# A change to a kernel

A Trainium2 kernel in raw Bass. Each change is traced through the code before it is run; then its result is given, and at the end why.

## The inputs

From the reference program:

~~~python
D_MODEL = 1024
BATCH = 1
SEQ = 512
DEPTH = 1
MIX_WIDTH = D_MODEL
DIFF_WIDTH = MIX_WIDTH // 2
RET_WIDTH = MIX_WIDTH - DIFF_WIDTH
N_DIFF_HEADS = 4
DIFF_V_DIM = DIFF_WIDTH // N_DIFF_HEADS
DIFF_QK_DIM = DIFF_V_DIM // 2
N_RET_HEADS = 4
RET_V_DIM = RET_WIDTH // N_RET_HEADS
RET_QK_DIM = RET_V_DIM // 2
DIFF_QK_COLS = N_DIFF_HEADS * 2 * DIFF_QK_DIM
RET_QK_COLS = N_RET_HEADS * RET_QK_DIM
SPLIT_SIZES = (DIFF_QK_COLS, DIFF_QK_COLS, DIFF_WIDTH, RET_QK_COLS, RET_QK_COLS, RET_WIDTH, RET_WIDTH)
SPLIT_POINTS = (512, 1024, 1536, 1792, 2048, 2560)
IN_COLS = 3072
ROPE_THETA = 500000.0
ROPE_FRACTION = 4
RET_THETA = 10000.0
Q_BLOCK = 128
RET_CHUNK = 128
N_KEYS = 128
N_EXPERTS = N_KEYS * N_KEYS
PEER_HEADS = 8
PEER_TOPK = 16
PEER_KEY_DIM = 256
PEER_TOKEN_BLOCK = 128
EPS = 1e-6
RWKV_HEAD = 64
D_RWKV = D_MODEL // 2
N_RWKV_HEADS = D_RWKV // RWKV_HEAD
DECAY_LORA = 64
AAA_LORA = 64
GATE_LORA = 160
LN_X_EPS = 64e-5
D_CONV = D_MODEL // 2
CONV_WIDTH = 3
def setup_inputs(seed=0):
    out = dict(first_inputs(seed))
    for name, value in second_inputs(seed + 1).items():
        if name != "x":
            out[name + "_2"] = value
    return out
def setup_inputs(seed=0):
    import zlib
    import numpy as np
    out = dict(_drawn_inputs(seed))
    spreads = {}
    factors = {'diff_lambda': 3.791,
     'ret_norm_g': 2.721,
     'b_gate_2': 8.0,
     'w_lora_w_2': 8.0,
     'a0_2': 5.353,
     'k_k_2': 3.568,
     'k_a_2': 3.192,
     'ln_x_w_2': 4.117,
     'ln_x_b_2': 8.0,
     'norm_xattn_2': 8.0,
     'norm_mem_2': 7.927,
     'norm_mlp_2': 6.406}
    for name, (base, spread) in spreads.items():
        noise = np.random.default_rng([zlib.crc32(name.encode()), seed]).standard_normal(out[name].shape)
        drawn = base * np.exp(spread * noise) if base else spread * noise
        out[name] = __import__('jax').numpy.asarray(drawn.astype(out[name].dtype))
    for name, factor in factors.items():
        out[name] = (out[name] * factor).astype(out[name].dtype)
    return out
~~~

## The kernel

This version passes the check below. Parts that the changes do not touch are left out, as marked.

~~~python
import math
import concourse.bass as bass
from concourse import mybir
# ... lines 4 to 9 stand in the diff
AX = mybir.AxisListType
P = 128
T = 512
TT = T // P
D = 1024
C = D // P
# ... lines 16 to 25 left out
PEER_HEADS = 8
TOPK = 16
LOWEST = -3.0e38
LISTS = 2 * PEER_HEADS
PICKS = PEER_HEADS * TOPK
# ... lines 31 to 42 left out
UP_DENSE = 2 * C
# ... lines 44 to 46 left out
H = T // 2
# ... lines 48 to 61 left out
        self.sem = ctx.enter_context(nc.semaphore(name))
# ... lines 63 to 65 left out
class Weights:
    AHEAD = 2
    def __init__(self, ctx, nc, sources, orders):
        self.nc = nc
        self.orders = orders
        self.raw = ctx.enter_context(nc.sbuf_tensor("weights_raw", [P, RING, UNIT], F32))
        self.hi = [ctx.enter_context(nc.sbuf_tensor(f"weights_hi{k}", [P, C, P], F32R)) for k in range(RING)]
        self.lo = [ctx.enter_context(nc.sbuf_tensor(f"weights_lo{k}", [P, C, P], F32R)) for k in range(RING)]
        self.loaded = [Signal(ctx, nc, f"weights_loaded{k}") for k in range(RING)]
        self.hi_ready = Signal(ctx, nc, "weights_hi_ready")
        self.lo_ready = Signal(ctx, nc, "weights_lo_ready")
# ... lines 77 to 79 left out
        self.u0 = 0
# ... lines 81 to 94 left out
    def load(self, sp, k, slot, dram, index, free=True):
        if free:
            sp.wait_ge(self.lo_ready.sem, k + (self.u0 + 1 - RING))
# ... lines 98 to 102 left out
    def load_stage(self, sp, n):
        first, last = self.u0 + RING, min(self.u0 + RING + n, self.total)
        v = first
        while v < last:
            dram, index = self.source(v)
            run = min(last - v, self.in_sequence(v))
            if run >= 2 * RING:
                with sp.Fori(0, run // RING) as i:
# ... lines 111 to 117 left out
    def hi_step(self, act, loop, k, per):
# ... lines 119 to 122 left out
        self.nc.scalar.activation(self.hi[slot][:, :, :], self.raw[:, slot, :].rearrange("p (c n) -> p c n", c=C),
                                  ACT.Copy).then_inc(self.hi_ready.sem, 1)
    def lo_step(self, eng, loop, k, per):
        slot = (self.u0 + k) % RING
        eng.wait_ge(self.hi_ready.sem, self.u0 + k + 1 if loop is None else loop * per + (self.u0 + k + 1))
        eng.tensor_tensor(self.lo[slot][:, :, :], self.raw[:, slot, :].rearrange("p (c n) -> p c n", c=C),
                                     self.hi[slot][:, :, :].bitcast(F32), ALU.subtract).then_inc(self.lo_ready.sem, 1)
    def lo_part(self, eng, loop, k, per, part, parts):
        slot = (self.u0 + k) % RING
        chunks = slice(part * C // parts, (part + 1) * C // parts)
        if part == 0:
            eng.wait_ge(self.hi_ready.sem, loop * per + (self.u0 + k + 1))
        ins = eng.tensor_tensor(self.lo[slot][:, chunks, :], self.raw[:, slot, :].rearrange("p (c n) -> p c n", c=C)[:, chunks, :],
                                self.hi[slot][:, chunks, :].bitcast(F32), ALU.subtract)
        if part == parts - 1:
            ins.then_inc(self.lo_ready.sem, 1)
    def multiply_chunk(self, pe, loop, k, per, out, acts, c):
        slot = (self.u0 + k) % RING
        if c == 0:
            pe.wait_ge(self.lo_ready.sem, loop * per + (self.u0 + k + 1))
        for n, (w, a) in enumerate(((self.hi, acts[0]), (self.hi, acts[1]), (self.lo, acts[0]))):
            mm = self.nc.tensor.matmul(out, w[slot][:, c, :], a[:, c, :], start=c == 0 and n == 0, stop=c == C - 1 and n == 2)
        return mm
    def multiply(self, pe, loop, k, per, out, acts, first=True, last=True, chunks=range(C), tokens=T, before_chunk=None):
        slot = (self.u0 + k) % RING
        pe.wait_ge(self.lo_ready.sem, self.u0 + k + 1 if loop is None else loop * per + (self.u0 + k + 1))
        hi, lo = acts
        n = 0
        for j, c in enumerate(chunks):
            if before_chunk:
                before_chunk(c)
            for w, a in ((self.hi, hi), (self.hi, lo), (self.lo, hi)):
                n += 1
                mm = self.nc.tensor.matmul(out, w[slot][:, c, :], a[:, j, 0:tokens],
                                           start=first and n == 1, stop=last and n == 3 * len(chunks))
        return mm
def build_program(nc, aps, out_t, stop=99):
# ... lines 160 to 171 left out
    with ctx:
# ... lines 173 to 176 left out
        def sb(name, shape, dt=F32, c=None, side="left"):
            name = fresh(name)
            return (c or ctx).enter_context(nc.sbuf_tensor(name, shape, dt, side=side))
        def sig(name):
            return Signal(ctx, nc, name)
        weights = Weights(ctx, nc, units, {names.index("u_conv"): CONV_ORDER, names.index("u_merge"): MERGE_ORDER})
# ... lines 183 to 187 left out
        psum = ctx.enter_context(nc.psum_tensor("psum", [P, 8, T], F32))
# ... lines 189 to 214 left out
        class Norm:
# ... lines 216 to 234 left out
            def lo_step(self, dve, c):
                self.there(dve, c)
                dve.wait_ge(pre_hi.sem, pre_hi.at(self.parts_before + c + 1))
                nc.vector.scalar_tensor_tensor(self.lo[:, c, :], self.src[:, c, 0:self.width], gains[:, self.gain, c:c + 1],
                                               self.hi[:, c, :].bitcast(F32), ALU.mult, ALU.subtract).then_inc(pre_lo.sem, 1)
# ... lines 240 to 270 left out
        class Parts:
# ... lines 272 to 275 left out
            def scalar_hi(self, act):
                for c, src, gain, other in self.parts:
                    if other is not None:
                        act.wait_ge(part_product.sem, part_product.at([part[0] for part in self.times].index(c) + 1))
                    nc.scalar.activation(self.hi[:, c, :], src, ACT.Copy, scale=gain).then_inc(pre_hi.sem, 1)
                for hi, lo, src in self.more:
                    nc.scalar.activation(hi, src, ACT.Copy).then_inc(pre_hi.sem, 1)
            def scalar_rstd(self, act):
                pass
            def vector(self, dve):
                for c, src, gain, other in self.times:
                    nc.vector.tensor_tensor(src, src, other, ALU.mult).then_inc(part_product.sem, 1)
                for n, (c, src, gain, other) in enumerate(self.parts):
                    dve.wait_ge(pre_hi.sem, pre_hi.at(n + 1))
                    nc.vector.scalar_tensor_tensor(self.lo[:, c, :], src, gain, self.hi[:, c, :].bitcast(F32),
                                                   ALU.mult, ALU.subtract).then_inc(pre_lo.sem, 1)
                for n, (hi, lo, src) in enumerate(self.more):
                    dve.wait_ge(pre_hi.sem, pre_hi.at(len(self.parts) + n + 1))
                    nc.vector.tensor_tensor(lo, src, hi.bitcast(F32), ALU.subtract).then_inc(pre_lo.sem, 1)
# ... lines 295 to 307 left out
        def linear(n, acts, evacuate, engine, tokens=T, prologue=False, norm=None, parts=None, more=(), before=None, then=None, along=None):
# ... lines 309 to 316 left out
            with ExitStack() as local, nc.Block() as block:
# ... lines 318 to 329 left out
                def evac(eng, loop, k):
                    eng.wait_ge(w.unit_done.sem, w.done(k) if loop is None else loop * RING + w.done(k))
                    evacuate(loop, k, psum[:, bank(k), 0:tokens]).then_inc(out_free.sem, 1)
# ... lines 333 to 392 left out
                def _(pe):
                    def chunk_there(c):
                        pre.chunk_there(pe, c)
                    def product(loop, k, before_chunk=None):
                        pe.wait_ge(out_free.sem, base + k + 1 if loop is None else loop * RING + (base + k + 1))
                        w.multiply(pe, loop, k, RING, psum[:, bank(k), 0:tokens], acts,
                                   tokens=tokens, before_chunk=before_chunk).then_inc(w.unit_done.sem, 1)
# ... lines 400 to 423 left out
        def scaled(dst, tokens=T):
            return lambda loop, k, bank: nc.vector.tensor_tensor(dst(at(loop, k)), bank, rstd[:, 0:tokens], ALU.mult)
# ... lines 426 to 470 left out
        def head_norm(src, average, eps, center, floor=None, products=None, finish=None, split_to=None):
            with ExitStack() as local, nc.Block() as block:
# ... lines 473 to 485 left out
                def _(act):
# ... lines 487 to 502 left out
                    if split_to:
                        for j in range(4):
                            act.wait_ge(gn_out.sem, gn_out.at(j + 1))
                            nc.scalar.activation(split_to[1][:, j, :], src[:, j, :], ACT.Copy, scale=split_to[0]).then_inc(split_hi_ready.sem, 1)
                @block.vector
                def _(dve):
                    if center:
                        for j in range(4):
                            dve.wait_ge(gn_mean.sem, gn_mean.at(j + 1))
                            nc.vector.tensor_tensor(src[:, j, :], src[:, j, :], psum[:, j, :], ALU.subtract).then_inc(gn_centred.sem, 1)
# ... lines 513 to 521 left out
                    if split_to:
                        for j in range(4):
                            dve.wait_ge(split_hi_ready.sem, split_hi_ready.at(j + 1))
                            nc.vector.scalar_tensor_tensor(split_to[2][:, j, :], src[:, j, :], split_to[0], split_to[1][:, j, :].bitcast(F32),
                                                           ALU.mult, ALU.subtract)
# ... lines 527 to 549 left out
        rest_read, gated = sig("later_projection_read"), sig("ret_gate_ready")
        average_set = sig("average_set")
        scale = DIFF_QK ** -0.5
# ... lines 553 to 568 left out
        with ExitStack() as local, nc.Block() as block:
# ... lines 570 to 584 left out
            local.close()
            mix_stack.close()
            acts_stack = ExitStack()
            ctx.enter_context(acts_stack)
            next_hi = sb("act_hi", [P, C, T], F32R, acts_stack)
# ... lines 590 to 596 stand in the diff
            queries = sb("queries", [P, LISTS, T], F32, peer_local)
            keys = sb("keys", [P, LISTS, P], F32, peer_local)
            keys_loaded = sig("keys_loaded")
            QUERY = REST + C
            free0 = out_free.base + RING
# ... lines 602 to 604 left out
            def _(sp):
# ... lines 606 to 615 left out
                sp.dma_start(iota[:, :], iota_in).then_inc(keys_loaded.sem, 16)
# ... lines 617 to 620 left out
            def _(pe):
# ... lines 622 to 629 left out
                def scores(it):
# ... lines 631 to 633 left out
                    for m in range(2):
                        rows = slice(64 * m, 64 * m + 64)
# ... lines 636 to 660 left out
                def ret_scores(it):
                    pair, kt = divmod(it, TT)
                    if it >= 2:
                        pe.wait_ge(ret_decayed.sem, 2 * (it - 1))
                    for g in range(2):
                        rows = slice(64 * g, 64 * g + 64)
                        nc.tensor.matmul(psum[:, 2 * (it % 2) + g, :], proj[rows, RK + pair, kt * P:(kt + 1) * P], proj[rows, RQ + pair, :],
# ... lines 668 to 723 left out
                for it in range(pair_steps):
                    pair, kt = divmod(it, TT)
                    if it == TT:
                        pe.wait_ge(gn_log.sem, gn_log.at(HEADS))
                    for g in range(2):
                        h = 2 * pair + g
# ... lines 730 to 771 left out
            def _(act):
# ... lines 773 to 791 left out
                def ret_copy(h):
                    act.wait_ge(ret_mixed.sem, 2 * TT * (h // 2) + 2 * (TT - 1) + h % 2 + 1)
                    nc.scalar.activation(ret_out[:, h, :], psum[:, BANK[h], :], ACT.Copy).then_inc(mixed_read.sem, 1)
# ... lines 795 to 803 left out
                def ret_hi(h):
                    act.wait_ge(part_product.sem, part_product.at(h + 1))
                    nc.scalar.activation(mix_hi[:, HEADS + h, :], ret_out[:, h, :], ACT.Copy, scale=gain_r[:, h:h + 1]).then_inc(split_hi_ready.sem, 1)
                for j in range(TURNS):
                    split(j)
                    act.wait_ge(v_turned.sem, j + 1)
                    nc.scalar.activation(proj[:, DV + j, :], psum[:, 4 + j % 2, :], ACT.Copy).then_inc(v_copied.sem, 1)
# ... lines 811 to 817 left out
                for it in range(steps):
# ... lines 819 to 822 left out
                    if it in TURN_AT:
                        j = TURN_AT.index(it)
                        act.wait_ge(v_turned.sem, TURNS + j + 1)
                        nc.scalar.activation(proj[:, RV + j, :], psum[:, 5, :], ACT.Copy).then_inc(v_copied.sem, 1)
# ... lines 827 to 829 left out
                    nc.scalar.activation(amap_t[:, h % 2, :, q * P:(q + 1) * P], psum[:, 4, :].rearrange("p (k q) -> p k q", k=TT),
                                         ACT.Copy).then_inc(turned_read.sem, 1)
# ... lines 832 to 834 left out
                    if q == TT - 1:
                        act.wait_ge(mixed.sem, h + 1)
                        nc.scalar.activation(diff_out[:, h, :], psum[:, 5, :], ACT.Copy).then_inc(mixed_read.sem, 1)
# ... lines 838 to 850 left out
                for j in range(HEADS):
                    act.wait_ge(gn_out.sem, gn_out.at(j + 1))
                    nc.scalar.activation(mix_hi[:, j, :], diff_out[:, j, :], ACT.Copy, scale=gain_d).then_inc(split_hi_ready.sem, 1)
# ... lines 854 to 856 left out
                for h in range(HEADS):
                    nc.scalar.activation(proj[:, RG + h, :], proj[:, RG + h, :], ACT.Silu).then_inc(gated.sem, 1)
# ... lines 859 to 870 left out
                def x_hi(c):
                    slab_read(act, c)
                    nc.scalar.activation(next_hi[:, c, :], x[:, c, :], ACT.Copy, scale=gains[:, 1, c:c + 1]).then_inc(pre_hi.sem, 1)
# ... lines 874 to 898 left out
            def _(dve):
# ... lines 900 to 942 left out
                nc.vector.tensor_tensor(neg_lam, small[:, 3:4], small[:, 2:3], ALU.subtract).then_inc(lam_step.sem, 1)
# ... lines 944 to 973 left out
                def centre(j):
                    dve.wait_ge(gn_mean.sem, gn_mean.at(j + 1))
                    nc.vector.tensor_tensor(ret_out[:, j, :], ret_out[:, j, :], psum[:, BANK[j], :], ALU.subtract).then_inc(gn_centred.sem, 1)
                def diff_lo(j):
                    dve.wait_ge(split_hi_ready.sem, split_hi_ready.at(j + 1))
                    nc.vector.scalar_tensor_tensor(mix_lo[:, j, :], diff_out[:, j, :], gain_d, mix_hi[:, j, :].bitcast(F32),
                                                   ALU.mult, ALU.subtract).then_inc(pre_lo.sem, 1)
# ... lines 981 to 983 left out
                def ret_gate(h):
                    dve.wait_ge(gn_out.sem, gn_out.at(HEADS + h + 1))
                    dve.wait_ge(gated.sem, h + 1)
                    nc.vector.tensor_tensor(ret_out[:, h, :], ret_out[:, h, :], proj[:, RG + h, :], ALU.mult).then_inc(part_product.sem, 1)
                def ret_lo(h):
                    dve.wait_ge(split_hi_ready.sem, split_hi_ready.at(HEADS + h + 1))
                    nc.vector.scalar_tensor_tensor(mix_lo[:, HEADS + h, :], ret_out[:, h, :], gain_r[:, h:h + 1], mix_hi[:, HEADS + h, :].bitcast(F32),
                                                   ALU.mult, ALU.subtract).then_inc(pre_lo.sem, 1)
                for it in range(pair_steps):
                    pair, kt = divmod(it, TT)
                    for g in range(2):
                        h = 2 * pair + g
# ... lines 996 to 1007 left out
                    if it == TT - 1:
                        for k in range(2):
                            w.lo_step(dve, None, REST + k + w.AHEAD, None)
# ... lines 1011 to 1027 left out
                def x_lo(c):
                    dve.wait_ge(pre_hi.sem, pre_hi.at(c + 1))
                    nc.vector.scalar_tensor_tensor(next_lo[:, c, :], x[:, c, :], gains[:, 1, c:c + 1], next_hi[:, c, :].bitcast(F32),
                                                   ALU.mult, ALU.subtract).then_inc(pre_lo.sem, 1)
                    add_squares(x_squares, x_sums, c, 4)
                for k in range(C):
                    dve.wait_ge(w.unit_done.sem, w.done(REST + k))
                    nc.vector.tensor_tensor(x[:, k, :], x[:, k, :], psum[:, k, :], ALU.add).then_inc(out_free.sem, 1)
                    w.lo_step(dve, None, REST + RING + k, None)
# ... lines 1037 to 1040 left out
                for k in range(LISTS):
                    dve.wait_ge(w.unit_done.sem, w.done(QUERY + k))
                    nc.vector.tensor_tensor(queries[:, k, :], psum[:, k % RING, :], rstd[:, :], ALU.mult).then_inc(out_free.sem, 1)
                    if k < LISTS - w.AHEAD:
                        w.lo_step(dve, None, QUERY + RING + k, None)
# ... lines 1046 to 1059 left out
        class Ups:
# ... lines 1061 to 1072 left out
            def copy(self, act, loop, k, per):
# ... lines 1074 to 1076 left out
                nc.scalar.activation(self.buffer[:, k % 2, :], psum[:, self.bank + k % 2, :], ACT.Copy).then_inc(up_copied.sem, 1)
# ... lines 1078 to 1087 left out
        gate_exp, picks_turned, picks_copied = sig("gate_exp_ready"), sig("picks_transposed"), sig("picks_copied")
# ... lines 1089 to 1091 left out
        local = peer_local
# ... lines 1093 to 1100 left out
        place = sb("best_places", [P, PICKS], U32, local)
        place_a = sb("best_first", [P, PICKS], U32, local)
        place_b = sb("best_second", [P, PICKS], U32, local)
        places = sb("best_places_f32", [P, 2, PICKS], F32, local)
        hot = sb("place_one_hot", [P, 2, PICKS, TOPK], F32, local)
# ... lines 1106 to 1115 stand in the diff
        ctx.enter_context(group_stack)
# ... lines 1117 to 1122 stand in the diff
        LOOP_UNITS = UP_DENSE * LOOP_TOKENS // T
        def turn_before(tile):
            return UP_TILE - (1 if tile == TT - 1 else 0)
# ... lines 1126 to 1133 stand in the diff
            def by_keys(eng, side):
                hot_h = hot[:, side, :, :].rearrange("p (h k) a -> p h k a", h=PEER_HEADS)
                keys_h = top_f[:, side::2, :].unsqueeze(2).to_broadcast([P, PEER_HEADS, TOPK, TOPK])
                return eng.tensor_tensor(hot_h, hot_h, keys_h, ALU.mult)
            @block.sync
            def _(sp):
# ... lines 1140 to 1143 left out
                sp.wait_ge(picks_copied.sem, TT)
# ... lines 1145 to 1149 left out
                with sp.Fori(0, T // LOOP_TOKENS) as i:
                    for u in range(LOOP_UNITS):
                        weights.load(sp, i * LOOP_UNITS + (u + RING), (weights.u0 + u) % RING, dram, i * LOOP_UNITS + (index + u + RING))
                        dense_ups.store(sp, i, u, LOOP_UNITS)
                        if (u + 1) * C % GSTEPS == 0:
                            half = u * C // GSTEPS
                            sp.wait_ge(dense_copied.sem, i * LOOP_STEPS + ((u + 1) * C + 2))
# ... lines 1157 to 1164 left out
            def _(pe):
# ... lines 1166 to 1174 left out
                def turn_picks(tile):
                    pe.wait_ge(choose.sem, CHOOSE_STEPS * (tile + 1))
                    if tile:
                        pe.wait_ge(picks_copied.sem, tile)
# ... lines 1179 to 1191 left out
                weights.u0 += TT * UP_TILE
                pe.sem_inc(dense_copied.sem, 2)
                pe.sem_inc(dense_ready.sem, HOTS)
                with pe.Fori(0, T // LOOP_TOKENS) as i:
                    for u in range(LOOP_UNITS):
# ... lines 1197 to 1208 stand in the diff
                for k in tail:
                    dense_ups.product(pe, k)
                weights.u0 -= TT * UP_TILE
            @block.scalar
            def _(act):
                def copy_scores(tile):
# ... lines 1215 to 1217 left out
                    nc.scalar.activation(scores_sb[:, tile % 2, :, :], psum[:, 0:4, :].rearrange("p b (l n) -> p (b l) n", n=P),
                                         ACT.Copy).then_inc(list_copied.sem, 1)
# ... lines 1220 to 1226 left out
                for tile in range(TT):
                    up_steps(range(tile * UP_TILE, tile * UP_TILE + 1))
                    if tile + 1 < TT:
                        copy_scores(tile + 1)
                    up_steps(range(tile * UP_TILE + 1, tile * UP_TILE + UP_EXP))
                    act.wait_ge(choose.sem, CHOOSE_STEPS * tile + 1)
# ... lines 1233 to 1240 stand in the diff
                act.sem_inc(gates_stored[1].sem, 16)
                with act.Fori(0, T // LOOP_TOKENS) as i:
                    for u in range(LOOP_UNITS):
                        half = u * C // GSTEPS
                        if u * C % GSTEPS == 0:
                            act.wait_ge(gates_stored[half].sem, i * 16 + 16)
                        weights.hi_step(act, i, u + weights.AHEAD, LOOP_UNITS)
                        for c in range(C):
# ... lines 1249 to 1255 stand in the diff
                    dense_ups.copy(act, None, k, None)
                weights.u0 -= TT * UP_TILE
            @block.gpsimd
            def _(pool):
                for tile in range(TT):
                    for k in range(tile * UP_TILE, (tile + 1) * UP_TILE):
                        if k == tile * UP_TILE + UP_EXP:
                            pool.wait_ge(first_j.sem, tile + 1)
# ... lines 1264 to 1286 stand in the diff
                    s = scores_sb[:, tile % 2, :, :]
                    for l in range(LISTS):
                        nc.vector.max(top_s[:, l, 0:8], s[:, l, :]).then_inc(top.sem, 1)
                    for l in range(LISTS):
                        dve.wait_ge(top.sem, n0 + l + 1)
# ... lines 1292 to 1302 left out
                    nc.vector.tensor_tensor(pairs, top_s[:, 0::2, :].unsqueeze(3).to_broadcast([P, PEER_HEADS, TOPK, TOPK]),
                                            top_s[:, 1::2, :].unsqueeze(2).to_broadcast([P, PEER_HEADS, TOPK, TOPK]), ALU.add).then_inc(top.sem, 1)
# ... lines 1305 to 1319 left out
                    gates = picks[:, 2, :].rearrange("p (h k) -> p h k", h=PEER_HEADS)
                    if tile:
                        dve.wait_ge(picks_turned.sem, tile)
                    nc.vector.tensor_tensor(gates, best[:, :, :], best[:, :, 0:1].to_broadcast([P, PEER_HEADS, TOPK]), ALU.subtract).then_inc(choose.sem, 1)
# ... lines 1324 to 1331 left out
                    for side, one_hots in ((1, first_j), (0, choose)):
                        nc.vector.tensor_tensor(hot[:, side, :, :], iota[:, 0:TOPK].unsqueeze(1).to_broadcast([P, PICKS, TOPK]),
                                                places[:, side, :].unsqueeze(2).to_broadcast([P, PICKS, TOPK]), ALU.is_equal).then_inc(one_hots.sem, 1)
# ... lines 1335 to 1337 left out
                    nc.vector.tensor_reduce(picks[:, 0, :], hot[:, 0, :, :], AX.X, ALU.add).then_inc(choose.sem, 1)
                    dve.wait_ge(second.sem, tile + 1)
                    nc.vector.tensor_reduce(picks[:, 1, :], hot[:, 1, :, :], AX.X, ALU.add).then_inc(choose.sem, 1)
                    dve.wait_ge(gate_exp.sem, tile + 1)
                    nc.vector.tensor_reduce(gate_sum[:, 0, :], gates, AX.X, ALU.add).then_inc(choose.sem, 1)
                    dve.wait_ge(choose.sem, m0 + 10)
                    nc.vector.reciprocal(gate_sum[:, 1, :], gate_sum[:, 0, :]).then_inc(gate_inv.sem, 1)
# ... lines 1345 to 1370 stand in the diff
        peer_stack.close()
        activated = sig("ffn_activated")
        read = sig("ffn_up_scaled")
        gated, ffn_hi, ffn_lo = sig("ffn_gated"), sig("ffn_hi_ready"), sig("ffn_lo_ready")
        gates_loaded = sig("gates_loaded")
        started = [False]
        def gates_of(g):
            return gates_dram[:, :, bass.ds(g * (C * GT), C * GT)].rearrange("b i n -> i b n")
# ... lines 1379 to 1386 left out
        def fast_tiles(stack, side):
            return (sb("token_sums_hi", [P, Q, 4, H], F32R, stack, side), sb("token_sums_lo", [P, Q, 4, H], F32R, stack, side),
                    sb("weight_sums_hi", [P, 3, Q, P], F32R, stack, side), sb("weight_sums_lo", [P, 3, Q, P], F32R, stack, side),
                    sb("weight_sums", [P, 4, Q, P], F32, stack, side))
        def feed_forward(groups, acts, function, gates, h_hi, h_lo, raw_act, raw_gated, tiles, gate_tile=None, first_group=0, following=None, preceding=None, final=None):
            w = weights
            u0, base, per = w.u0, out_free.base, 2 * C
            a0, g0, h0, r0 = activated.base, gated.base, ffn_lo.base, read.base
# ... lines 1395 to 1418 left out
            with nc.Block() as block:
                @block.sync
                def _(sp):
                    if preceding:
                        preceding.sync(sp)
                    if gates and not first_group:
                        sp.dma_start(gate_tile[:, :, :], gates_of(0)).then_inc(gates_loaded.sem, 16)
                    dram, index = w.source(u0)
                    with sp.Fori(0, groups - 1) as i:
                        for k in range(per):
                            w.load(sp, i * per + (k + RING), (u0 + k) % RING, dram, i * per + (index + k + RING))
                            if gates and k == per - RING - 1:
                                sp.wait_ge(gated.sem, i * C + (g0 + C))
# ... lines 1432 to 1449 left out
                def _(pe):
# ... lines 1451 to 1474 left out
                    def unit_part(slot, e):
                        return lambda q: (w.hi[slot][:, 2 * q + e, :], w.lo[slot][:, 2 * q + e, :])
                    def weight_sum(s):
                        return lambda q: (s_hi[:, s - 2, q, :], s_lo[:, s - 2, q, :])
                    def block_of(e, half):
                        tokens = slice(half * H, (half + 1) * H)
                        return lambda q: (h_hi[:, 2 * q + e, tokens], h_lo[:, 2 * q + e, tokens])
# ... lines 1482 to 1504 left out
                    def p3(i, p):
                        unit_ready(pe, w.lo_ready, i, units_of(p)[0])
                        product(beside(p, 1), weight_sum(4), block_of(1, 1), stop=True).then_inc(fast_product.sem, 1)
                    def p7(i, p):
                        unit_ready(pe, w.lo_ready, i, units_of(p)[1])
# ... lines 1510 to 1557 left out
                def _(act):
# ... lines 1559 to 1561 left out
                    def inner_hi_step(i, k):
                        act.wait_ge(gated.sem, i * C + (g0 + k + 1))
                        nc.scalar.activation(h_hi[:, k, :], raw(k), ACT.Copy).then_inc(ffn_hi.sem, 1)
                    def tokens_hi(i, q):
                        after(act, t_summed, TOKEN_SUMS, i, q, 4)
                        nc.scalar.activation(t_hi[:, q, :, :], raw_pair(q).rearrange("p a (h t) -> p (a h) t", h=2), ACT.Copy).then_inc(t_hi_ready.sem, 1)
                    def s1_hi(i, p):
# ... lines 1569 to 1571 left out
                        nc.scalar.activation(halves(w.hi[slot])[:, :, 0, :], s_raw[:, 0, :, :], ACT.Copy).then_inc(s_hi_ready.sem, 1)
                    def a22_hi(i, p):
# ... lines 1574 to 1576 left out
                        nc.scalar.activation(halves(w.hi[slot])[:, :, 1, :], raw_halves(slot)[:, :, 1, :], ACT.Copy).then_inc(w.hi_ready.sem, 1)
                    def sum_hi(i, p, s, product):
# ... lines 1579 to 1584 left out
                        nc.scalar.activation(s_hi[:, s - 2, :, :], s_raw[:, s - 1, :, :], ACT.Copy).then_inc(s_hi_ready.sem, 1)
# ... lines 1586 to 1653 left out
                def _(dve):
# ... lines 1655 to 1657 left out
                    def gate(i, k):
# ... lines 1659 to 1665 left out
                        nc.vector.tensor_tensor(one, one, other, ALU.mult).then_inc(gated.sem, 1)
                    def inner_lo_step(i, k):
                        dve.wait_ge(ffn_hi.sem, i * C + (g0 + k + 1))
                        nc.vector.tensor_tensor(h_lo[:, k, :], raw(k), h_hi[:, k, :].bitcast(F32), ALU.subtract).then_inc(ffn_lo.sem, 1)
                    def token_sums(i, q):
                        pair = raw_pair(q)
                        upper, lower = (pair[:, n, :].rearrange("p (h t) -> p h t", h=2) for n in range(2))
                        dve.wait_ge(ffn_lo.sem, i * C + (h0 + 2 * q + 2))
                        nc.vector.tensor_tensor(upper, pair[:, :, H:T], upper, ALU.subtract).then_inc(t_summed.sem, 1)
                        after(dve, t_summed, TOKEN_SUMS, i, q, 1)
                        nc.vector.tensor_tensor(lower[:, 1, :], lower[:, 1, :], upper[:, 0, :], ALU.subtract).then_inc(t_summed.sem, 1)
                        after(dve, t_summed, TOKEN_SUMS, i, q, 2)
                        nc.vector.tensor_tensor(lower[:, 0, :], lower[:, 0, :], lower[:, 1, :], ALU.subtract).then_inc(t_summed.sem, 1)
                    def tokens_lo(i, q):
                        dve.wait_ge(t_hi_ready.sem, i * Q + (t_hi_ready.base + q + 1))
                        nc.vector.tensor_tensor(t_lo[:, q, :, :], raw_pair(q).rearrange("p a (h t) -> p (a h) t", h=2),
                                                t_hi[:, q, :, :].bitcast(F32), ALU.subtract).then_inc(t_lo_ready.sem, 1)
# ... lines 1683 to 1686 left out
                    def sum_2(i, p):
                        after(dve, s_first, FIRST_SUMS, i, p, 1)
                        a11 = raw_halves(slots_of(p)[0])[:, :, 0, :]
                        nc.vector.tensor_tensor(s_raw[:, 1, :, :], s_raw[:, 0, :, :], a11, ALU.subtract).then_inc(s_first.sem, 1)
                    def sum_3(i, p):
                        a11, a21 = (raw_halves(slot)[:, :, 0, :] for slot in slots_of(p))
                        nc.vector.tensor_tensor(s_raw[:, 2, :, :], a11, a21, ALU.subtract).then_inc(s_summed.sem, 1)
                    def sum_4(i, p):
                        after(dve, s_first, FIRST_SUMS, i, p, 2)
                        a12 = raw_halves(slots_of(p)[0])[:, :, 1, :]
                        nc.vector.tensor_tensor(s_raw[:, 3, :, :], a12, s_raw[:, 1, :, :], ALU.subtract).then_inc(s_summed.sem, 1)
                    def a1_lo(i, p):
                        k, slot = units_of(p)[0], slots_of(p)[0]
                        unit_ready(dve, w.hi_ready, i, k)
                        nc.vector.tensor_tensor(w.lo[slot][:, :, :], w.raw[:, slot, :].rearrange("p (c n) -> p c n", c=C),
                                                w.hi[slot][:, :, :].bitcast(F32), ALU.subtract).then_inc(fast_lo.sem, 1)
# ... lines 1703 to 2175 left out
        with ExitStack() as local, nc.Block() as block:
# ... lines 2177 to 2192 left out
            def _(pe):
# ... lines 2194 to 2201 left out
                def lora_products(first):
                    for tile in range(first, first + 2):
                        tokens, j = slice(1 + tile * P, 1 + (tile + 1) * P), tile
# ... lines 2205 to 2317 left out
            def _(dve):
# ... lines 2319 to 2323 left out
                def k_steps(first):
                    pair = range(first, first + 2)
# ... lines 2326 to 2440 left out
        with ExitStack() as local, nc.Block() as block:
# ... lines 2442 to 2483 left out
            def _(pe):
# ... lines 2485 to 2497 left out
                def pair(c, n):
# ... lines 2499 to 2809 left out
        with ExitStack() as local, nc.Block() as block:
# ... lines 2811 to 2817 left out
            def _(pe):
                def act_there(c):
                    pe.wait_ge(pre_lo.sem, pre_lo.at(c + 1))
                def gates(u):
# ... lines 2822 to 2931 left out
        class Tail:
# ... lines 2933 to 2965 left out
            def lo_step(self, dve, unit):
                weights.lo_step(dve, None, unit - self.UNITS, None)
            def multiply(self, pe, unit, out, acts, chunks=range(C), first=True, last=True, more=False, tokens=T, before_chunk=None):
                hi, lo = (a[:, chunks[0]:chunks[-1] + 1, :] for a in acts)
                mm = weights.multiply(pe, None, unit - self.UNITS, None, out, (hi, lo), first=first, last=last, chunks=chunks,
                                      tokens=tokens, before_chunk=before_chunk)
# ... lines 2972 to 3416 left out
~~~

## The check

Each version is built for the chip and then run in the instruction-level simulator with its race detector on. The run must end, and the outputs must be finite and agree with the reference within bounds. A version can fail by a data race, a semaphore race, a deadlock, NaN or inf, wrong values, a read of memory that it has not written, or a refusal by the build. The simulator fills memory that was never written with NaN and refuses most reads of bytes that still belong to an earlier tile. The race detector takes semaphore waits and drains, with what follows from them, as order. Queue order serves between TensorE's matmuls and transposes, except in the row-tile case below; on another engine it does not order a compute instruction's write after an earlier compute instruction's read, whatever the distance. It also counts as data races, when nothing orders them, two engines on one PSUM bank and 32-partition quadrant, reads included; two matmuls from different row tiles of one tiling mode into one bank and quadrant; and two Pool instructions in which different Q7 cores both read or both write the same 16 partitions, the cores being counted from each operand's start partition. A wait on an engine's compute instruction covers its earlier compute instructions. Most reads of SBUF or PSUM bytes last written under another tensor's name are refused, padding included.

## Change 1, to the kernel above

~~~diff
--- before.py
+++ after.py
@@ -4,6 +4,7 @@
 from contextlib import ExitStack
 F32 = mybir.dt.float32
 F32R = mybir.dt.float32r
+F16 = mybir.dt.float16
 U32 = mybir.dt.uint32
 ALU = mybir.AluOpType
 ACT = mybir.ActivationFunctionType
@@ -590,7 +591,10 @@
             next_lo = sb("act_lo", [P, C, T], F32R, acts_stack)
             peer_stack = ExitStack()
             ctx.enter_context(peer_stack)
-            picks_t = sb("picks_t", [P, 3, T], F32, peer_stack)
+            keys_of_picks = sb("keys_of_picks", [P, 2, T], F16, peer_stack)
+            gates_t = sb("scaled_gates", [P, T], F32, peer_stack)
+            gates_hi = sb("scaled_gates_hi", [P, T], F16, peer_stack)
+            gates_lo = sb("scaled_gates_lo", [P, T], F16, peer_stack)
             iota = sb("iota", [P, P], F32, peer_stack)
             up_buffer = sb("up_products", [P, 2, T], F32, peer_stack)
             peer_local = ExitStack()
@@ -1106,10 +1110,9 @@
         picks = sb("picks", [P, 3, PICKS], F32, local)
         gate_sum = sb("gate_sum", [P, 2, PEER_HEADS], F32, local)
         peer_local.close()
-        hot1_ready, hot2_ready, dense_ready, dense_copied = (sig(n) for n in ("first_one_hots_ready", "gated_one_hots_ready", "dense_gates_ready", "dense_gates_copied"))
-        iota_placed = sig("iota_in_psum")
-        places_of_keys = psum[:, 7, 0:P]
-        hot2_raw, hot2_gated = sig("odd_second_one_hots_ready"), sig("odd_second_one_hots_gated")
+        hot1_ready, hot2_ready, dense_ready, dense_copied = (sig(n) for n in ("first_one_hots_ready", "second_one_hots_gated_hi", "dense_gates_ready", "dense_gates_copied"))
+        tables_ready = sig("gate_tables_ready")
+        hot2_raw, hot2_gated = sig("second_one_hots_ready"), sig("second_one_hots_gated_lo")
         gates_stored = [sig(f"gates_stored{k}") for k in range(2)]
         ups_loaded = sig("up_group_loaded")
         group_stack = ExitStack()
@@ -1117,6 +1120,8 @@
         group = sb("up_group", [P, C, T], F32, group_stack, "right")
         QUAD = 4
         HOTS = 4
+        OCT = 2 * QUAD
+        GATE_SCALE = 2.0 ** 15
         GSTEPS = GT // QUAD
         LOOP_TOKENS = 2 * GT
         LOOP_STEPS = LOOP_TOKENS // QUAD
@@ -1126,8 +1131,10 @@
         def load_ups(sp, g):
             sp.dma_start(group[:, :, :], ups_dram[bass.ds(g * C, C)].rearrange("c p t -> p c t")).then_inc(ups_loaded.sem, 16)
         with ExitStack() as local, nc.Block() as block:
-            hot1 = [sb("hot1", [P, QUAD, P], F32, local) for _ in range(HOTS)]
-            hot2 = [sb("hot2", [P, QUAD, P], F32, local) for _ in range(HOTS)]
+            hot1 = [sb("hot1", [P, QUAD, P, 2], F16, local) for _ in range(HOTS // 2)]
+            hot2_hi = [sb("hot2_hi", [P, QUAD, P, 2], F16, local) for _ in range(HOTS // 2)]
+            hot2_lo = [sb("hot2_lo", [P, QUAD, P, 2], F16, local) for _ in range(HOTS // 2)]
+            key_pairs = sb("key_pairs", [P, P, 2], F16, local)
             stage = sb("gates_stage", [P, 2, N_KEYS, GT], F32, local)
             tail = range(UP_DENSE, UP_DENSE + UP_TAIL)
             ups, dense_ups = Ups(TT * UP_TILE, 5, up_buffer), Ups(UP_DENSE + UP_TAIL, 5, up_buffer)
@@ -1197,12 +1204,15 @@
                         dense_ups.free_bank(pe, i, u, LOOP_UNITS)
                         for c in range(C):
                             n, k = u * C + c, c % 2
-                            pe.wait_ge(hot1_ready.sem, i * LOOP_STEPS + (n + 1))
-                            gated_hots = hot2_gated if k else hot2_ready
-                            pe.wait_ge(gated_hots.sem, i * (LOOP_STEPS // 2) + (n // 2 + 1))
+                            if k == 0:
+                                for s in (hot1_ready, hot2_ready, hot2_gated):
+                                    pe.wait_ge(s.sem, i * (LOOP_STEPS // 2) + (n // 2 + 1))
                             pe.wait_ge(dense_copied.sem, i * LOOP_STEPS + (n + 1))
                             for t in range(QUAD):
-                                mm = nc.tensor.matmul(psum[:, k, t * P:(t + 1) * P], hot1[c % HOTS][:, t, :], hot2[c % HOTS][:, t, :], start=True, stop=True)
+                                pair, side = (k * QUAD + t) // 2, t % 2
+                                first = hot1[n // 2 % 2][:, pair, :, side]
+                                nc.tensor.matmul(psum[:, k, t * P:(t + 1) * P], first, hot2_hi[n // 2 % 2][:, pair, :, side], start=True, stop=False)
+                                mm = nc.tensor.matmul(psum[:, k, t * P:(t + 1) * P], first, hot2_lo[n // 2 % 2][:, pair, :, side], start=False, stop=True)
                             mm.then_inc(dense_ready.sem, 1)
                             mm = weights.multiply_chunk(pe, i, u, LOOP_UNITS, psum[:, dense_ups.bank + u % 2, :], (act_hi, act_lo), c)
                         mm.then_inc(weights.unit_done.sem, 1)
@@ -1233,8 +1243,10 @@
                     nc.scalar.activation(picks[:, 2, :], picks[:, 2, :], ACT.Exp).then_inc(gate_exp.sem, 1)
                     up_steps(range(tile * UP_TILE + UP_EXP, tile * UP_TILE + turn_before(tile)))
                     act.wait_ge(picks_turned.sem, tile + 1)
-                    nc.scalar.activation(picks_t[:, :, tile * P:(tile + 1) * P], psum[:, 4, 0:3 * P].rearrange("p (r t) -> p r t", r=3),
-                                         ACT.Copy).then_inc(picks_copied.sem, 1)
+                    tokens = slice(tile * P, (tile + 1) * P)
+                    nc.scalar.activation(keys_of_picks[:, :, tokens], psum[:, 4, 0:2 * P].rearrange("p (r t) -> p r t", r=2), ACT.Copy)
+                    nc.scalar.activation(gates_t[:, tokens], psum[:, 4, 2 * P:3 * P], ACT.Copy, scale=GATE_SCALE)
+                    nc.scalar.activation(gates_hi[:, tokens], psum[:, 4, 2 * P:3 * P], ACT.Copy, scale=GATE_SCALE).then_inc(picks_copied.sem, 1)
                     up_steps(range(tile * UP_TILE + turn_before(tile), (tile + 1) * UP_TILE))
                 weights.u0 += TT * UP_TILE
                 act.sem_inc(gates_stored[0].sem, 16)
@@ -1249,7 +1261,8 @@
                             n = u * C + c
                             act.wait_ge(dense_ready.sem, i * LOOP_STEPS + (n + HOTS + 1))
                             nc.scalar.activation(stage[:, half, :, n % GSTEPS * QUAD:(n % GSTEPS + 1) * QUAD],
-                                                 psum[:, c % 2, :].rearrange("p (t j) -> p j t", t=QUAD), ACT.Copy).then_inc(dense_copied.sem, 1)
+                                                 psum[:, c % 2, :].rearrange("p (t j) -> p j t", t=QUAD), ACT.Copy,
+                                                 scale=1.0 / GATE_SCALE).then_inc(dense_copied.sem, 1)
                         dense_ups.copy(act, i, u, LOOP_UNITS)
                 for k in tail:
                     weights.hi_step(act, None, k + weights.AHEAD, None)
@@ -1264,23 +1277,12 @@
                             by_keys(nc.gpsimd, 1).then_inc(second.sem, 1)
                         weights.lo_step(pool, None, k + weights.AHEAD, None)
                 weights.u0 += TT * UP_TILE
-                with pool.Fori(0, T // LOOP_TOKENS) as i:
-                    for n in range(LOOP_STEPS):
-                        if n % C in (2, 4, 6):
-                            weights.lo_part(pool, i, n // C + weights.AHEAD, LOOP_UNITS, n % C // 2 - 1, 3)
-                        if n % 2:
-                            pool.wait_ge(hot2_raw.sem, i * (LOOP_STEPS // 2) + (n // 2 + 1))
-                            hot = hot2[n % HOTS]
-                            nc.gpsimd.tensor_tensor(hot[:, :, :], hot[:, :, :],
-                                                    picks_t[:, 2, bass.ds(i * LOOP_TOKENS + n * QUAD, QUAD)].unsqueeze(2).to_broadcast([P, QUAD, P]),
-                                                    ALU.mult).then_inc(hot2_gated.sem, 1)
                 for k in tail:
                     weights.lo_step(pool, None, k + weights.AHEAD, None)
                 weights.u0 -= TT * UP_TILE
             @block.vector
             def _(dve):
                 dve.wait_ge(keys_loaded.sem, 32)
-                nc.vector.tensor_copy(places_of_keys, iota[:, :]).then_inc(iota_placed.sem, 1)
                 for tile in range(TT):
                     n0 = TOP_STEPS * tile
                     dve.wait_ge(list_copied.sem, tile + 1)
@@ -1345,26 +1347,30 @@
                     dve.wait_ge(gate_inv.sem, tile + 1)
                     nc.vector.tensor_tensor(gates, gates, gate_sum[:, 1, :].unsqueeze(2).to_broadcast([P, PEER_HEADS, TOPK]), ALU.mult).then_inc(choose.sem, 1)
                 weights.u0 += TT * UP_TILE
-                dve.wait_ge(iota_placed.sem, 1)
                 dve.wait_ge(picks_copied.sem, TT)
-                def one_hots(hot, r, i, n):
-                    return nc.vector.tensor_tensor(hot[:, :, :], places_of_keys.unsqueeze(1).to_broadcast([P, QUAD, P]),
-                                                   picks_t[:, r, bass.ds(i * LOOP_TOKENS + n * QUAD, QUAD)].unsqueeze(2).to_broadcast([P, QUAD, P]),
-                                                   ALU.is_equal)
-                def gated_one_hots(hot, i, n):
-                    for t in range(QUAD):
-                        token = i * LOOP_TOKENS + (n * QUAD + t)
-                        ins = nc.vector.tensor_scalar(hot[:, t, :], places_of_keys, picks_t[:, 1, bass.ds(token, 1)], picks_t[:, 2, bass.ds(token, 1)],
-                                                      ALU.is_equal, ALU.mult)
-                    return ins
+                nc.vector.tensor_copy(key_pairs[:, :, :], iota[:, :].unsqueeze(2).to_broadcast([P, P, 2])).then_inc(tables_ready.sem, 1)
+                nc.vector.tensor_tensor(gates_lo[:, :], gates_t[:, :], gates_hi[:, :], ALU.subtract).then_inc(tables_ready.sem, 1)
+                dve.wait_ge(tables_ready.sem, 2)
+                def by_pair(values):
+                    return values.rearrange("p (q e) -> p q e", e=2).unsqueeze(2).to_broadcast([P, QUAD, P, 2])
+                def tokens_of(i, m):
+                    return bass.ds(i * LOOP_TOKENS + m * OCT, OCT)
+                def one_hots(hot, r, i, m):
+                    return nc.vector.tensor_tensor(hot[:, :, :, :], key_pairs[:, :, :].unsqueeze(1).to_broadcast([P, QUAD, P, 2]),
+                                                   by_pair(keys_of_picks[:, r, tokens_of(i, m)]), ALU.is_equal)
+                def gated(out, hot, gates, i, m):
+                    return nc.vector.tensor_tensor(out[:, :, :, :], hot[:, :, :, :], by_pair(gates[:, tokens_of(i, m)]), ALU.mult)
                 with dve.Fori(0, T // LOOP_TOKENS) as i:
-                    for n in range(LOOP_STEPS):
-                        dve.wait_ge(dense_ready.sem, i * LOOP_STEPS + (n + 1))
-                        one_hots(hot1[n % HOTS], 0, i, n).then_inc(hot1_ready.sem, 1)
-                        if n % 2:
-                            one_hots(hot2[n % HOTS], 1, i, n).then_inc(hot2_raw.sem, 1)
-                        else:
-                            gated_one_hots(hot2[n % HOTS], i, n).then_inc(hot2_ready.sem, 1)
+                    for m in range(LOOP_STEPS // 2):
+                        first, hi, lo = hot1[m % 2], hot2_hi[m % 2], hot2_lo[m % 2]
+                        dve.wait_ge(dense_ready.sem, i * LOOP_STEPS + 2 * (m + 1))
+                        one_hots(lo, 1, i, m).then_inc(hot2_raw.sem, 1)
+                        one_hots(first, 0, i, m).then_inc(hot1_ready.sem, 1)
+                        dve.wait_ge(hot2_raw.sem, i * (LOOP_STEPS // 2) + (m + 1))
+                        gated(hi, lo, gates_hi, i, m).then_inc(hot2_ready.sem, 1)
+                        gated(lo, lo, gates_lo, i, m).then_inc(hot2_gated.sem, 1)
+                        if m % (C // 2) == 1:
+                            weights.lo_step(dve, i, m // (C // 2) + weights.AHEAD, LOOP_UNITS)
                 weights.u0 -= TT * UP_TILE
         weights.u0 += TT * UP_TILE
         weights.u0 += UP_DENSE + UP_TAIL
~~~

### Trace

1. The diff, hunk by hunk.
- F16 is added.
- `picks_t` becomes `keys_of_picks` [P,2,T] F16, `gates_t` F32, `gates_hi` and `gates_lo` F16.
- `places_of_keys` (PSUM bank 7) and `iota_placed` go. `tables_ready` comes. `hot2_raw`, `hot2_ready` and `hot2_gated` change meaning.
- `OCT` = 8, `GATE_SCALE` = 2^15.
- `hot1`, `hot2_hi` and `hot2_lo` get two buffers each of [P,4,P,2] F16, and `key_pairs` is new.
- PE waits once per two steps and issues two matmuls per token.
- ACT writes three tables per tile out of bank 4, and later copies out with scale 2^-15.
- Pool loses its loop, which held `lo_part` and the gating multiply.
- DVE builds eight tokens of one-hots per trip and takes over `weights.lo_step`.

2. Space. Each one-hot buffer is 4·128·2·2 = 2048 B. Old: 8 × 2048 = 16384 B. New: 6 × 2048 + 512 = 12800 B. The pick tables were 3·512·4 = 6144 B; now they are 2048 + 2048 + 1024 + 1024 = 6144 B. Nothing grows.

3. Tables. Who writes them before they are read? ACT writes `keys_of_picks`, `gates_t` and `gates_hi` for 128 tokens per tile, and only the third activation increments `picks_copied`. A wait on an engine's compute instruction covers its earlier compute instructions, so `dve.wait_ge(picks_copied.sem, TT)` covers all twelve writes. `key_pairs` and `gates_lo` are then written, and `dve.wait_ge(tables_ready.sem, 2)` stands before their readers. `iota` is covered by `keys_loaded` >= 32.

4. Values. Keys up to 127 are exact in fp16. A normalised gate is at most 1, so the scaled gate is at most 32768, below fp16's 65504. The residual `gates_t - gates_hi` is at most about 8 and is itself kept to 11 bits. The one-hot factor is 0 or 1, so the products are exact. ACT's `scale=1.0 / GATE_SCALE` undoes the scale. The error is about 2^-22 relative, and no overflow appears.

5. PE indices. For step n, k = n%2, and tokens t = 0..3 give flat index 4k+t, so pair = (4k+t)//2 and side = t%2. For k=1, t=3: pair 3, side 1, token 7. `by_pair` lays out token 2q+e the same way. Buffer n//2%2 equals m%2.

6. Accumulation. `start=True, stop=False`, then `start=False, stop=True` on the same 128 columns. The next token's start clears the written bits of the bank's quadrants but not the data, as the Trainium skill's PSUM page states, and the previous group is already complete. `multiply_chunk` uses the ups' banks (5 and 6), while the gates use banks 0 and 1. Closed.

7. Buffer reuse. PE pre-increments `dense_ready` by 4. DVE m=0 waits for 2, m=1 for 4, m=2 for 6. At 6, steps n=0 and n=1 are finished, which are the readers of buffer 0. LOOP_UNITS·C = (16·2GT/512)·8 = GT/2 = LOOP_STEPS, so the last m needs i·LOOP_STEPS + LOOP_STEPS, reachable with the initial 4. No deadlock here. PE at n=0 waits for 1 on each of three semaphores, all supplied by m=0.

8. Order inside DVE trip m=0, with lo = `hot2_lo[0]`:
- (a) `one_hots(lo, 1, i, m).then_inc(hot2_raw.sem, 1)` writes lo.
- (b) `one_hots(first, 0, i, m)` writes `hot1[0]`.
- wait `hot2_raw` >= 1.
- (c) `gated(hi, lo, gates_hi, i, m).then_inc(hot2_ready.sem, 1)` reads lo and writes hi.
- (d) `gated(lo, lo, gates_lo, i, m).then_inc(hot2_gated.sem, 1)` reads lo and writes lo.

Is (a) to (c) ordered? Yes, by the wait. (a) to (d) is ordered by the same wait. Is (c)'s read of lo ordered before (d)'s write of lo? The only increment that reports (c) before (d) is `hot2_ready`, and the only waiter on it is PE. No DVE wait or drain stands between (c) and (d).

The check's terms say that on an engine other than TensorE queue order does not order a write after an earlier read, whatever the distance. Both instructions cover the same 2048 bytes per partition. The pair is unordered on every schedule and recurs for every m.

9. Could a later wait cover it? PE's wait on `hot2_ready` comes back to DVE only through `dense_ready` at m+2, after (d) of this trip. PE itself waits for `hot2_gated` of (d) before stepping, so nothing returns in time. The passing code is careful in such places: in `token_sums`, `after(dve, t_summed, ..., 1)` stands before `lower[:, 1, :]` is rewritten, and `dve.wait_ge(choose.sem, m0 + 10)` stands after the reduce that reads `gates`.

10. The moved `lo_step`. Pool's tile phase ends with lo for loop units 0 and 1. DVE does loop unit 2 at m=1. Both increment `lo_ready`. What orders pool's unit 1 before DVE's unit 2? DVE waits for `hi_ready` of unit 2, from ACT after its copy of the last tile-phase unit, which needs PE's product of that unit and so only lo of unit -1. DVE's `second` wait covers pool only up to `UP_EXP` of the last tile. `dense_ready` >= 4 is met by PE's initial increment. No printed line orders the two increments, so PE's `lo_ready` waits for units 0 and 1 could be met by DVE's increment. The body of `hi_step` is partly left out. This is a probable semaphore race, later than step 8.

11. The return to pool in the tail. DVE's last `lo_step` is at m%4 == 1 and is followed by two more trips, whose `hot1_ready` gates PE's last steps. ACT's final `dense_ready` wait follows these, and then the tail's `hi_step`, which pool waits for. That handover is ordered.

12. Operand rules. The 4-D patterns are one partition dim plus three free dims. DVE reads fp16 and fp32 in SBUF, all tiles spanning 128 partitions from partition 0. Nothing accumulates in low precision on DVE. No refusal shows.

13. Weighing. The in-place `gated(lo, lo, ...)` behind `gated(hi, lo, ...)` is certain and is met in the first trip of the DVE loop. The `lo_ready` handover comes one trip later and depends partly on hidden lines. The forecast is a data race on `hot2_lo`.

Verdict before the run: it fails with a data race (chance of passing: 7 in 100).

### Result

The version failed with a semaphore race.

~~~text
SemaphoreRace: DVE (I-6741) increments semaphore 105:weights_lo_ready from 90 to 91 and is not ordered after PE (I-4566)'s wait for it >= 89, which can be met by Pool (I-5782) (incremented it to 89) and also by this update: on hardware the wait may pass after either.
~~~

## Trying a fix

Step 10 found this: PE's wait for 89 is loop unit 0, Pool supplied 89 (and 90), and DVE's 90 to 91 is `weights.lo_step` for unit 2. DVE must first see Pool's count 90. Step 8's unordered write of `lo` is mended as well.

~~~diff
--- before.py
+++ after.py
@@ -1352,4 +1352,5 @@
                 nc.vector.tensor_tensor(gates_lo[:, :], gates_t[:, :], gates_hi[:, :], ALU.subtract).then_inc(tables_ready.sem, 1)
                 dve.wait_ge(tables_ready.sem, 2)
+                dve.wait_ge(weights.lo_ready.sem, weights.u0 + weights.AHEAD)
                 def by_pair(values):
                     return values.rearrange("p (q e) -> p q e", e=2).unsqueeze(2).to_broadcast([P, QUAD, P, 2])
@@ -1369,4 +1370,5 @@
                         dve.wait_ge(hot2_raw.sem, i * (LOOP_STEPS // 2) + (m + 1))
                         gated(hi, lo, gates_hi, i, m).then_inc(hot2_ready.sem, 1)
+                        dve.wait_ge(hot2_ready.sem, i * (LOOP_STEPS // 2) + (m + 1))
                         gated(lo, lo, gates_lo, i, m).then_inc(hot2_gated.sem, 1)
                         if m % (C // 2) == 1:
~~~

With `weights.u0` at 88 the new wait is for 90, Pool's last count before the tail, so every DVE increment follows the increments that PE counted. Pool's work up to 90 needs nothing from DVE's loop, so no deadlock is expected. The wait on `hot2_ready` orders the in-place write after the read. No space is added. Left-out lines of `hi_step` and operand rules for the fp16 patterns remain the risk. Chance of passing: 80 in 100.

The patched version passed the check.

The pass bears out the wait for 90 as the cure of the reported race. The pass does not show that the wait on `hot2_ready` was needed, so step 8's race stays unproven. The first wait stands wider than the message asked: it holds back even trip m=0, which makes no `lo_ready` increment, and so gives up its overlap with Pool's last splits. The second answers step 8, not the message. The patched version was not run on a chip.

## Why change 1 failed

For a wait for at least a count, an uncounted increment is safe when it is ordered after the wait, or after the increments that the wait counted. The message states the check's side of this rule. DVE's update met neither condition: its own wait was on `hi_ready`, which ACT supplies.

Before the change Pool made these splits throughout, with `lo_part` in its loop, so one engine's order protected them.

A chip could be harmed too. The Trainium skill's architecture page says that engines synchronize only through semaphores, so PE could pass early and read `self.lo` of unit 0 while Pool is still writing it. How likely that is was not run.

The trace in hindsight. Step 10 found the cause, but step 13 ranked it below step 8 and forecast a data race on `hot2_lo`. The failing run named no data race, although `gated(hi, lo, gates_hi, i, m)` and `gated(lo, lo, gates_lo, i, m)` run in m=0, a trip before the reported update. The stated rule on a write after an earlier read supports step 8, but calling the race certain went further than the runs show. Whether the pair is safe on a chip was not run.

Step 13 also discounted step 10 as depending "partly on hidden lines". That dependence is real, since lines 119 to 122 of `hi_step` are left out, but the printed lines already made the case strong. Pool finishes units 0 and 1, and `lo_step` waits only on `hi_ready`. The printed wait in `load` is `k + (self.u0 + 1 - RING)`, for unit 2 a count of 91 - `RING`, which demands 90 only if `RING` is 1. `AHEAD` = 2 with slots taken modulo `RING` rules that out.

Step 11's chain for the return to Pool agrees with the result: the patched version adds no wait there and passes.

To carry over. When increments of one counting semaphore move from one engine to another mid-kernel, check each wait that the new engine's first update could help to meet too early: the update must be ordered after that wait, or after the old engine's increments that the wait counted. A wait on a different producer's semaphore does not by itself give that order, unless a chain of waits leads back to one of the two.
